# A change to a kernel

A Trainium2 kernel in raw Bass. Each change is traced through the code before it is run; then its result is given, and at the end why.

## The inputs

From the reference program:

~~~python
D_MODEL = 1024
BATCH = 1
SEQ = 256
DEPTH = 2
N_META = 16
D_MIX = D_MODEL
ATTN_WIDTH = D_MIX // 2
CONV_CH = D_MIX - ATTN_WIDTH
N_ATTN_HEADS = 4
V_HEAD_DIM = ATTN_WIDTH // N_ATTN_HEADS
HEAD_DIM = V_HEAD_DIM // 2
QK_WIDTH = N_ATTN_HEADS * 2 * HEAD_DIM
IN_WIDTH = 2 * QK_WIDTH + ATTN_WIDTH + 2 * CONV_CH
CONV_WIDTH = 31
D_FF = -(-8 * D_MODEL // (3 * 256)) * 256
ROPE_THETA = 10000.0
Q_BLOCK = 128
NORM_EPS = 1e-5
DEPTH_2 = 1
GDN_HEADS = 8
GDN_DK = 128
GDN_DV = 128
GDN_CONV = 4
GDN_CHUNK = 64
DIL_PATTERN = ((128, 1), (512, 4), (2048, 16))
DIL_HEADS_PER_GROUP = 4
DIL_HD = 128
DIL_BLOCK = 128
N_EXPERTS = 64
TOP_K = 8
N_GROUPS = 8
TOPK_GROUPS = 4
D_EXPERT = 256
D_SHARED = 256
ROUTE_SCALE = 2.5
MOE_TOKEN_BLOCK = 512
EPS = 1e-6
GDN_QK_W = GDN_HEADS * GDN_DK
GDN_V_W = GDN_HEADS * GDN_DV
N_DIL_GROUPS = len(DIL_PATTERN)
DIL_HEADS = N_DIL_GROUPS * DIL_HEADS_PER_GROUP
DIL_W = DIL_HEADS * DIL_HD
DIL_OUT_W = DIL_HEADS_PER_GROUP * DIL_HD
def setup_inputs(seed=0):
    out = dict(first_inputs(seed))
    for name, value in second_inputs(seed + 1).items():
        if name != "x":
            out[name + "_2"] = value
    return out
def setup_inputs(seed=0):
    import zlib
    import numpy as np
    out = dict(_drawn_inputs(seed))
    spreads = {}
    factors = {'gdn_norm_g_2': 3.454, 'dil_q_norm_g_2': 6.506, 'dil_k_norm_g_2': 4.086}
    for name, (base, spread) in spreads.items():
        noise = np.random.default_rng([zlib.crc32(name.encode()), seed]).standard_normal(out[name].shape)
        drawn = base * np.exp(spread * noise) if base else spread * noise
        out[name] = __import__('jax').numpy.asarray(drawn.astype(out[name].dtype))
    for name, factor in factors.items():
        out[name] = (out[name] * factor).astype(out[name].dtype)
    return out
~~~

## The kernel

This version passes the check below. Parts that the changes do not touch are left out, as marked.

~~~python
from contextlib import ExitStack
import math
import numpy as np
import concourse.bass as bass
from concourse import mybir
ALU = mybir.AluOpType
ACT = mybir.ActivationFunctionType
F32 = mybir.dt.float32
F32R = mybir.dt.float32r
I32 = mybir.dt.int32
BF16 = mybir.dt.bfloat16
AX_X = mybir.AxisListType.X
ds = bass.ds
P = 128
D = 1024
DC = D // P
# ... lines 17 to 19 left out
L = SEQ + META
HEADS = 4
HD = 64
# ... lines 23 to 28 left out
TAIL = 32
EPS1 = 1e-5
UNITS = [(0, 0), (0, 1), (1, 0), (1, 1), (2, 0), (2, 1), "tail", (3, 0), (3, 1)]
# ... lines 32 to 34 left out
BANK = {name: i % 4 for i, name in enumerate(WORK)}
# ... lines 36 to 38 left out
READER |= {n: ("raw_ready", j + 1) for j, n in enumerate(ROT)} | {"r" + n: ("rot_used", j + 1) for j, n in enumerate(ROT)}
# ... lines 40 to 47 left out
DENSE_POS, ADA_POS = ([IN_SLOTS + i for i, kind in enumerate(BEHIND_IN.split()) if (kind == "a") == ada] for ada in (False, True))
assert len(ADA_POS) == ADA_SLOTS and len(DENSE_POS) == PE_SLOTS - IN_SLOTS
T = SEQ
GH = 8
# ... lines 52 to 54 left out
EXPERTS = 64
# ... lines 56 to 63 left out
ORDER = ("K0 K1 K2 K3 Z0 Q0 Q1 Z1 Q2 Q3 Z2 V0 V1 V2 V3 Z3 dq0 dq1 dq2 dk0 dk1 dk2 dv0 dv1 dv2 "
         "eq0 eq1 eq2 ek0 ek1 ek2 ev0 ev1 ev2 G0 G1 G2 G3 G4 G5 G6 G7 UG0 UG1 UD0 UD1 UG2 UG3").split()
CONV = "K0 K1 K2 K3 Q0 Q1 Q2 Q3 V0 V1 V2 V3".split()
TURNS2 = "K0 K1 K2 K3 V0 V1 V2 V3".split()
SUMS = "K0 K1 K2 K3 Q0 Q1 Q2 Q3 dq0 dq1 dq2 dk0 dk1 dk2 eq0 eq1 eq2 ek0 ek1 ek2 y0 y1 y2 y3".split()
DVS = "dv0 dv1 dv2 ev0 ev1 ev2".split()
UP_BANK = {"UG0": 2, "UG1": 3, "UD0": 4, "UD1": 6, "UG2": 0, "UG3": 1}
# ... lines 71 to 74 left out
PLACE = {name: i for i, name in enumerate([*ORDER, *OUTS])}
# ... lines 76 to 84 left out
QMIX, QFFN, QADA, QC, QCW, QGN, QDQ, QDK, QAL, QDT, QRB = np.cumsum([0, 8, 8, 48, 8, 96, 1, 1, 1, 1, 1]).tolist()
# ... lines 86 to 106 left out
def build(nc, args, dbg=None):
    stream, xT, par1, consts, final_g, out = (args[k] for k in ("stream", "xT", "par1", "consts", "final_g", "out"))
    par2_d, consts2, w_ba_d, w_router_d = (args[k] for k in ("par2", "consts2", "w_ba", "w_router"))
# ... lines 110 to 112 left out
    with ExitStack() as ctx:
# ... lines 114 to 134 left out
        causal, tail_mask = cst[:, o_mask:o_mask + P], cst[:, o_mask + P:o_mask + P + TAIL]
        o_tie = o_mask + P + TAIL
# ... lines 137 to 141 left out
        root = sb("root", [P, HEADS, L])
        inv = sb("inv", [P, HEADS, L])
        at = [0]
        def carve(*shape):
            n = int(np.prod(shape))
            v = big[:, at[0]:at[0] + n]
            at[0] += n
            assert at[0] <= 30900, at
            if len(shape) == 2:
                v = v.rearrange("p (a b) -> p a b", a=shape[0])
            if len(shape) == 3:
                v = v.rearrange("p (a b c) -> p a b c", a=shape[0], b=shape[1])
            return v
        sq = carve(DC, L)
        zpad = carve(CC, PAD + L)
        conv = carve(CC, L)
        sgl = carve(CC, L)
        raw = carve(8, L)
        qz = [carve(HEADS, L)]
        kk = carve(HEADS, L)
        vT = carve(HEADS, L)
        V = carve(3, HEADS, P)
        rt1 = carve(2, L)
        rt2 = carve(2, L)
        after_w_in = at[0]
        qz.append(carve(HEADS, L))
        Pr = carve(2, 2, L)
        Pt = carve(2, L)
        A = carve(2, L)
        aT = carve(3, 2, P)
        o_sb = carve(8, P)
        at[0] += 64
        cat = carve(DC, L)
        xc = carve(CC, L)
        lsq = carve(CC, L)
        at[0] += 2 * CC * L
        at[0] += 4 * P
        attn_end = at[0]
        at[0] = attn_end + 2 * SLOT
        aT_tail = carve(3, P)
        o_tail = carve(P)
        dg = carve(3, P)
        at[0] = PAD * CC + 2176 + CC * L
        hff = carve(FC, L)
        sgu = carve(2, L)
        at[0] = 15896
        hnf = carve(DC, L)
        at[0] = attn_end
# ... lines 190 to 194 left out
        ps = ctx.enter_context(nc.psum_tensor("ps", [P, 8, 512], F32))
        par2 = sb("par2", [P, NPAR2])
        w_ba = sb("w_ba", [P, DC, 16])
# ... lines 198 to 209 left out
        hm = hn[:, :, 0:T]
# ... lines 211 to 283 left out
        def sem(name, per_layer=0):
            SEM[name] = ctx.enter_context(nc.semaphore(name))
            COUNT[name] = per_layer
            return SEM[name]
# ... lines 288 to 293 left out
        ring_full = [sem(f"ring_full{j}") for j in range(RING)]
        slot_done = sem("slot_done", PE_SLOTS)
        zeroed = sem("zeroed")
        h_added = sem("h_added", 16)
        par_ready = sem("par_ready", 1)
        sq_ready = sem("sq_ready", 7)
        norm_sum = sem("norm_sum", 2)
        norm_root = sem("norm_root", 2)
        hn_ready = sem("hn_ready", 16)
        lam_step = sem("lam_step", 3)
        even_full = sem("even_full", IN_SLOTS + OUT_SLOTS + 3)
        glu_sig = sem("glu_sig", 4)
        glu_done = sem("glu_done", 4)
        raw_ready = sem("raw_ready", 8)
        rot_full = sem("rot_full", 8)
        rot_used = sem("rot_used", 8)
        qk_ready = sem("qk_ready", 12)
        vT_ready = sem("vT_ready", 4)
        vt_full = sem("vt_full", 4)
        v_ready = sem("v_ready", 8)
        conv_ready = sem("conv_ready", 1)
        q_zeroed = sem("q_zeroed", 2)
        ln_step = sem("ln_step", 8)
        conv_out = sem("conv_out", 1)
        s_full = sem("s_full", 9)
        smax = sem("smax", 9)
        exp_done = sem("exp_done", 18)
        a_ready = sem("a_ready", 9)
        at_full = sem("at_full", 9)
        at_ready = sem("at_ready", 9)
        o_full = sem("o_full", 9)
        o_squared = sem("o_squared", 11)
        ada_loaded = sem("ada_loaded")
        cos_done = sem("cos_done", 8)
        ada_done = sem("ada_done", ADA_SLOTS)
        diag_ready = sem("diag_ready", 9)
        on_full = sem("on_full", 5)
        attn_out = sem("attn_out", 5)
# ... lines 332 to 433 left out
        def W(eng, name, value, l=0):
            eng.wait_ge(SEM[name], l * COUNT[name] + value)
# ... lines 436 to 438 left out
        def of_use(l):
            return slice(META if l >= DEPTH - 1 else 0, L)
# ... lines 441 to 447 left out
        def _(sp):
# ... lines 449 to 453 left out
            sp.dma_start(par2[:, :], par2_d).then_inc(loaded, 16)
            sp.dma_start(w_ba[:, :, :], w_ba_d).then_inc(loaded, 16)
# ... lines 456 to 470 left out
            def blocks_apart():
# ... lines 472 to 474 left out
                for b in range(8):
                    r = slice(16 * b, 16 * b + 16)
                    sp.dma_start(A16[r, :, :], to_blocks[r].rearrange("r q j -> q r j")).then_inc(small_moved, 16)
            def inverses_back():
# ... lines 479 to 482 left out
                for b in range(8):
                    r = slice(16 * b, 16 * b + 16)
                    for i, mat in enumerate((MT, MU)):
# ... lines 486 to 533 left out
        def _(pe):
# ... lines 535 to 551 left out
            def pair(w, rhs, banks, order=range(DC), cols=L, wait=None, even=True):
                for n in range(2):
                    for q, k in enumerate(order):
# ... lines 555 to 567 left out
            for l in range(DEPTH):
# ... lines 569 to 575 left out
                def take(name):
                    i = WORK.index(name)
                    if i >= 4:
                        W(pe, *READER[WORK[i - 4]], l)
                    return ps[:, BANK[name], :]
                def chunk(slot_name, n, name):
                    s = IN_ORDER.index(slot_name)
                    w = weights(s)
                    bank = take(name)
                    for k in range(DC):
                        if slot_name == "glu1" and n == 0:
                            W(pe, "hn_ready", k + 1, l)
                        m = mm(bank[:, 0:L], w[:, k, n, :], hn[:, k, :], start=k == 0, stop=k == DC - 1)
                    m.then_inc((even_full, slot_done)[n], 1)
                def raw_chunk(n, ks):
                    w = weights(0)
                    bank = ps[:, BANK[("v0", "g0")[n]], :]
                    for k in ks:
                        if n == 0:
                            W(pe, "raw_step", k + 1, l)
                        m = mm(bank[:, 0:L], w[:, k, n, :], cat[:, k, :], start=k == 0, stop=k == DC - 1)
                    return m
                def rotate(name):
                    j = ROT.index(name)
                    bank = take("r" + name)
                    W(pe, "raw_ready", j + 1, l)
                    mm(bank[:, 0:L], rot, raw[:, j, :], start=True, stop=True).then_inc(rot_full, 1)
                def turn_v(j):
                    bank = take(f"t{j}")
                    W_alone(pe, "vT_ready", j + 1, l)
                    for t, (k0, kn) in enumerate(KEY_TILES):
                        m = nc.tensor.transpose(bank[0:kn, t * P:t * P + P], vT[:, j, k0:k0 + kn], ident)
                    m.then_inc(vt_full, 1)
                def scores(u):
                    head, t = UNITS[u]
                    keys = (t + 1) * P
                    if u == 0:
                        W(pe, "q_zeroed", 2, l)
                    W(pe, "qk_ready", 3 * head + 3, l)
                    if u >= 2:
                        W(pe, "exp_done", 2 * (u - 3 if u == 8 else u - 1), l)
                    bank = ps[:, 4 + u % 2, 0:2 * keys].rearrange("p (c k) -> p c k", c=2)
                    for c in range(2):
                        mm(bank[:, c, :], qz[c][:, head, t * P:(t + 1) * P], kk[:, head, 0:keys], start=True, stop=False)
                        m = mm(bank[:, c, keys - P:keys], ident, causal, start=False, stop=True)
                    m.then_inc(s_full, 1)
                def tail_scores():
                    W(pe, "qk_ready", 12, l)
                    for c in range(2):
                        bank = take(f"s{c}")
                        for head in range(HEADS):
                            mm(bank[TAIL * head:TAIL * head + TAIL, 0:L], qz[c][:, head, L - TAIL:L], kk[:, head, :],
                               start=True, stop=False, tile_position=(0, TAIL * head))
                        m = mm(bank[:, L - TAIL:L], ident, tail_mask, start=False, stop=True)
                    m.then_inc(s_full, 1)
                def key_tiles(u):
                    return KEY_TILES[0:(3 if UNITS[u] == "tail" else UNITS[u][1] + 1)]
                def turn_probs(u):
                    if u >= 1:
                        W(pe, "at_ready", u, l)
                    W_alone(pe, "a_ready", u + 1, l)
                    for kt, (k0, kn) in enumerate(key_tiles(u)):
                        m = nc.tensor.transpose(ps[0:kn, 6, kt * P:kt * P + P], A[:, u % 2, k0:k0 + kn], ident)
                    m.then_inc(at_full, 1)
                def weigh(u):
                    if u >= 1:
                        W(pe, "o_squared", u, l)
                    W(pe, "at_ready", u + 1, l)
                    tiles = key_tiles(u)
                    for kt, (k0, kn) in enumerate(tiles):
                        if UNITS[u] == "tail":
                            for head in range(HEADS):
                                q = slice(TAIL * head, TAIL * head + TAIL)
                                m = mm(ps[q, 7, 0:P], aT_tail[0:kn, kt, q], V[0:kn, kt, head, :],
                                       start=kt == 0, stop=kt == 2, tile_position=(0, TAIL * head))
                        else:
                            head, t = UNITS[u]
                            W(pe, "v_ready", 2 * head + 2, l)
                            n = u - (u > 6)
                            m = mm(ps[:, 7, 0:P], aT[:, n % 3, kt, :], V[:, kt, head, :], start=kt == 0, stop=kt == t)
                    m.then_inc(o_full, 1)
                def finish(i):
                    bank = (5, 4, 6, 7, 5)[i]
# ... lines 659 to 661 left out
                    for q, u in enumerate(us):
                        W(pe, "diag_ready", u + 1, l)
                        o = o_tail if u == 6 else o_sb[:, u - (u > 6), :]
                        m = mm(ps[:, bank, q * P:q * P + P], o, dg[:, u % 3, :], start=True, stop=True)
# ... lines 666 to 669 left out
                mm(ps[:, 6, 0:2], ones[0:HD, :], small[0:HD, 0:2], start=True, stop=True).then_inc(lam_step, 1)
# ... lines 671 to 712 left out
                bank = take("mu")
                for c in range(CC):
                    m = mm(bank[:, 0:L], ones, conv[:, c, :], start=c == 0, stop=c == CC - 1)
# ... lines 716 to 722 left out
                bank = take("var")
                for c in range(CC):
                    m = mm(bank[:, 0:L], ones, lsq[:, c, :], start=c == 0, stop=c == CC - 1)
# ... lines 726 to 739 left out
                def product(out, w, at_, x, k, first, last):
                    hi, lo = x
                    for i, (a, b) in enumerate(((w[0], hi), (w[1], hi), (w[0], lo))):
# ... lines 743 to 845 left out
            def project(name, start=0, end=16, first=False):
# ... lines 847 to 849 left out
                if i < SPLIT:
                    pairs = [(slot(B2 + i, 0), hm)]
# ... lines 852 to 857 left out
                for q in range(start, end):
# ... lines 859 to 861 left out
                    for j, (w, x_) in enumerate(pairs):
# ... lines 863 to 874 left out
                elif name in CONV:
                    pe.wait_ge(gsq, CONV.index(name) + 1)
                    src = sqd[:, j % 2, :]
                else:
                    pe.wait_ge(gemm_out, at(name) + 1)
                    src = sqd[:, at(name) % 2, :]
                if j >= 1:
                    pe.wait_ge(mroot, j if j <= 14 else j - 1)
                mm(ps[:, sum_bank(j), :], ones, src, start=True, stop=True).then_inc(msum, 1)
            def turn4(bank, src):
                for a in range(2):
                    for t in range(2):
                        m = nc.tensor.transpose(ps[:, bank, (2 * a + t) * P:(2 * a + t + 1) * P],
                                                src[:, a, t * P:(t + 1) * P], ident)
                return m
            def decays():
                for o in range(2):
                    for k in range(DC):
                        m = mm(ps[0:GH, 4, o * T:(o + 1) * T], w_ba[:, k, o * GH:(o + 1) * GH], hm[:, k, :],
                               start=k == 0, stop=k == DC - 1)
                m.then_inc(ba_full, 1)
            def dil_scores(d):
                hs, t = divmod(d, 2)
                pe.wait_ge(mnorm, SUMS.index(("dk2", "ek2")[hs // 2]) + 1)
                if d == 0:
                    pe.wait_ge(oc_out, 4)
                    pe.wait_ge(mroot, 14)
                else:
                    pe.wait_ge(dmask, d)
                x_ = dqk[hs // 2]
                for g in range(DG):
                    e = 3 * (hs % 2) + g
                    m = mm(flat[:, 4 * 512 + g * T:4 * 512 + g * T + (t + 1) * P],
                           x_[:, e, t * P:(t + 1) * P], x_[:, 6 + e, 0:(t + 1) * P], start=True, stop=True)
                m.then_inc(ds_full, 1)
            def dil_turn(d):
# ... lines 911 to 943 left out
            def decay_rows():
                pe.wait_ge(gdiag_ready, 1)
                for o, src in enumerate((gt_[:, 5, :], gt_[:, 0, :])):
# ... lines 947 to 985 left out
            project("Q1")
# ... lines 987 to 992 left out
            square_sum("Q1")
# ... lines 994 to 1026 left out
            def inv_tu(m_):
# ... lines 1028 to 1032 left out
                for hh in heads:
                    c = slice((hh % 4) * P, (hh % 4 + 1) * P)
# ... lines 1035 to 1050 left out
            for b in range(4):
                p, heads = batch(b)
                bank = (6, 7, 2, 3)[b]
# ... lines 1054 to 1057 left out
                for hh in heads:
                    m = mm(ps[:, bank, (hh % 4) * P:(hh % 4 + 1) * P], kbg[:, p, hh, :], MU[:, p, hh, :],
# ... lines 1060 to 1070 left out
            def chunk_out(c, name):
                p, r = c // 2, slice(CHUNK * (c % 2), CHUNK * (c % 2) + CHUNK)
# ... lines 1073 to 1161 left out
            def up_gdn(name):
                i, bank = at(name), UP_BANK[name]
# ... lines 1164 to 1167 left out
                if bank < 2:
                    pe.wait_ge(gemm_out, at("G7") + 1)
                for n in range(2):
                    for k in range(DC):
                        for j, (w, y) in enumerate(((hi, yo_hi), (lo, yo_hi), (hi, yo_lo))):
                            m = mm(ps[:, bank, n * T:(n + 1) * T], w[:, k, n, :], y[:, k, :], start=k + j == 0,
                                   stop=k == DC - 1 and j == 2)
                m.then_inc(slot_done, 1)
            def up_dil(name):
# ... lines 1177 to 1179 left out
                for n in range(4):
                    for k in range(4):
                        for j, (w, y) in enumerate(((hi, yb_hi), (lo, yb_hi), (hi, yb_lo))):
# ... lines 1183 to 1191 left out
            def project_out(name):
                hi, lo = (w.rearrange("p (k n c) -> p k n c", k=8, n=2) for w in both_of(name))
                first = name == "O0"
                for ks in ((range(6), range(6, DC)) if first else (range(DC),)):
                    for n in range(2):
                        for k in ks:
                            if first and n == 0 and k % 2 == 0:
                                W(pe, "xlo_ready", 4 + k // 2, DEPTH)
                            for j, (w, y) in enumerate(((hi, mg_hi), (lo, mg_hi), (hi, mg_lo))):
# ... lines 1201 to 1207 left out
            for t in range(2):
                for k in range(DC):
                    pe.wait_ge(hm_ready, DC + k + 1)
                    m = mm(ps[:, 6, t * EXPERTS:(t + 1) * EXPERTS], hm[:, k, t * P:(t + 1) * P], w_r[:, k, :],
                           start=k == 0, stop=k == DC - 1)
            m.then_inc(router_full, 1)
            for g in range(4):
                for i in range(4):
                    k = 4 * (g % 2) + i
                    m = nc.tensor.transpose(ps[:, (4, 7, 2, 3)[g], i * P:(i + 1) * P],
                                            hm[:, k, (g // 2) * P:(g // 2 + 1) * P], ident)
                m.then_inc(tm_full, 1)
            ET, EJ = divmod(EX0, RING)
            for b in range(2):
                w = slot(EJ + b, ET).rearrange("p (k n c) -> p k n c", k=8, n=2)
                for n in range(2):
                    for k in range(DC):
                        m = mm(ps[:, b, n * T:(n + 1) * T], w[:, k, n, :], hm[:, k, :], start=k == 0, stop=k == DC - 1)
# ... lines 1226 to 1249 left out
            def gather(part):
                for k in range(2 * part, 2 * part + 2):
                    for t in range(2):
                        for i, piece in enumerate(hrow):
# ... lines 1254 to 1256 left out
            def turn_places(q):
                mine = slice(q * P, q * P + P)
# ... lines 1259 to 1263 left out
            def scatter(q, quarters=range(4), last=False):
                for quarter in quarters:
                    for c in range(2 * quarter, 2 * quarter + 2):
                        for i, piece in enumerate((yhi, ylo)):
# ... lines 1268 to 1271 left out
            def two_blocks(out, lhs, ws, **flags):
                for i in range(2):
                    r = slice(BS * i, BS * i + BS)
                    m = mm(out[r], lhs[:, r], ws[i], tile_position=(0, BS * i), **flags)
# ... lines 1276 to 1358 left out
        def _(act):
            f = nc.scalar.activation
            def squares(l):
                cols = of_use(l - 1)
                for i, (a, b) in enumerate(((0, 4), (4, 5), (5, 6), (6, 7), (7, 8))):
# ... lines 1364 to 1366 left out
            def root_of_mean(l, which, eps):
                cols = of_use(l - 1 + which)
                W(act, "norm_sum", which + 1, l)
                f(root[:, 0, cols], ps[:, 7, cols], ACT.Sqrt, bias=eps, scale=1.0 / D).then_inc(norm_root, 1)
            act.wait_ge(x_loaded, 16)
            act.wait_ge(zeroed, 4)
            for l in range(DEPTH):
# ... lines 1374 to 1390 left out
                def gate_out(c):
# ... lines 1392 to 1395 left out
                    f(sgl[:, c, :], work(f"g{c}", L) if c else sgl[:, 0, :], ACT.Sigmoid, bias=par[:, PBG + 4 + c:PBG + 5 + c]).then_inc(glu_sig, 1)
# ... lines 1397 to 1402 left out
                def turned_value_out(j):
                    W(act, "vt_full", j + 1, l)
                    bank = work(f"t{j}", 3 * P).rearrange("p (t e) -> p t e", t=3)
                    f(V[:, 0:2, j, :], bank[:, 0:2, :], ACT.Copy).then_inc(v_ready, 1)
                    f(V[0:META, 2, j, :], bank[0:META, 2, :], ACT.Copy).then_inc(v_ready, 1)
                def exps(u):
# ... lines 1409 to 1411 left out
                    for c in range(2):
                        if UNITS[u] == "tail":
                            keys, src = L, work(f"s{c}", L)
                        else:
                            keys = (UNITS[u][1] + 1) * P
                            src = ps[:, 4 + u % 2, c * keys:(c + 1) * keys]
                        f(Pr[:, u % 2, c, 0:keys], src, ACT.Exp,
                          bias=small[:, 8 + 4 * (u % 2) + c:9 + 4 * (u % 2) + c], scale=HD ** -0.5,
                          accum_out=small[:, 17 + 4 * (u % 2):18 + 4 * (u % 2)] if c else tiny[:, u:u + 1]).then_inc(exp_done, 1)
                def probs_out(u):
                    W(act, "at_full", u + 1, l)
                    bank = ps[:, 6, 0:3 * P].rearrange("p (t q) -> p t q", t=3)
                    if UNITS[u] == "tail":
                        f(aT_tail[0:META, 2, :], bank[0:META, 2, :], ACT.Copy)
                        f(aT_tail[:, 0:2, :], bank[:, 0:2, :], ACT.Copy).then_inc(at_ready, 1)
                    else:
                        n, full = u - (u > 6), UNITS[u][1] + 1
                        f(aT[:, n % 3, 0:full, :], bank[:, 0:full, :], ACT.Copy).then_inc(at_ready, 1)
# ... lines 1430 to 1480 left out
                f(root[:, 1, :], work("var", L), ACT.Sqrt, bias=small[:, 60:61], scale=1.0 / (CC * P)).then_inc(ln_step, 1)
# ... lines 1482 to 1503 left out
                for head in range(HEADS):
                    W(act, "attn_out", 5, l)
                    f(xhi[:, head, kept], cat[:, head, kept], ACT.Copy).then_inc(xhi_ready, 1)
# ... lines 1507 to 1531 left out
            def first_root(i, eps):
                W(act, "norm_sum", i + 1, DEPTH)
                f(root[:, i, 0:T], ps[:, 7 - i, 0:T], ACT.Sqrt, bias=eps, scale=1.0 / D).then_inc(norm_root, 1)
            first_root(0, small[:, 63:64])
            def token_squares():
# ... lines 1537 to 1540 left out
                f(root[:, 0, 0:T], ps[:, 7, 0:T], ACT.Sqrt, bias=e2, scale=1.0 / D).then_inc(norm_root, 1)
            def shift(which, col):
                for c in range(DC):
                    act.wait_ge(hm_scaled, DC * which + c + 1)
                    f(hm[:, c, :], hm[:, c, :], ACT.Identity, bias=mod[:, col + c:col + c + 1]).then_inc(hm_ready, 1)
# ... lines 1546 to 1552 left out
            def head_root(name):
# ... lines 1554 to 1557 left out
                f(root2[:, j % 2, :], ps[:, sum_bank(j), :], ACT.Sqrt, bias=e2, scale=1.0 if name in CONV else 1.0 / P)\
                    .then_inc(mroot, 1)
            def turned_out(full, value, bank, dest, a0, done):
                act.wait_ge(full, value)
                src = ps[:, bank, :].rearrange("p (a t e) -> p a t e", a=2, t=2)
# ... lines 1563 to 1584 left out
            def conv_in(name):
# ... lines 1586 to 1592 left out
                for a in range(2):
                    w = par2[:, tap(name, a, 3):tap(name, a, 3) + 1]
                    m = f(gacc[:, n % 2, a, :], bank_of(name)[:, a * T:(a + 1) * T], ACT.Copy, scale=w)
                m.then_inc(gemm_out, 1)
            def conv_act(name):
                n, i = CONV.index(name), int(name[1])
                act.wait_ge(gconv, n + 1)
                dst = vsg[:, i % 2] if name[0] == "V" else {"K": gk, "Q": gq}[name[0]][:, 2 * i:2 * i + 2, :]
                f(dst, gacc[:, n % 2], ACT.Silu).then_inc(gsilu, 1)
                if name[0] != "V":
                    act.wait_ge(gsilu, n + 1)
                    if n >= 2:
                        act.wait_ge(msum, n - 1)
                    f(sqd[:, n % 2, :], dst.rearrange("p a b -> p (a b)"), ACT.Square).then_inc(gsq, 1)
# ... lines 1607 to 1621 left out
                i = ORDER.index(name)
                if name[1] == "v":
                    to = dV["de".index(name[0])][int(name[2])]
                    f(to, bank_of(name).rearrange("p (t a e) -> p t a e", t=2, a=2), ACT.Copy).then_inc(gemm_out, 1)
                else:
                    e = 2 * int(name[2]) + 6 * (name[1] == "k")
                    f(dqk["de".index(name[0])][:, e:e + 2, :].rearrange("p a b -> p (a b)"), bank_of(name), ACT.Copy).then_inc(chain_a, 1)
                    f(sqd[:, i % 2, :], bank_of(name), ACT.Square).then_inc(gemm_out, 1)
            g8 = region(16512, 4, T)
            def decays_first():
                act.wait_ge(ba_full, 1)
                CA = [0]
                def alink(ins):
                    CA[0] += 1
                    ins.then_inc(chain_a, 1)
                    act.wait_ge(chain_a, CA[0])
                alink(f(g8[0:GH, 0, :], ps[0:GH, 4, 0:T], ACT.Sigmoid))
                alink(f(g8[0:GH, 1, :], ps[0:GH, 4, T:2 * T], ACT.Identity, bias=par2[0:GH, QDT:QDT + 1]))
                alink(f(g8[0:GH, 2, :], g8[0:GH, 1, :], ACT.Abs))
                alink(f(g8[0:GH, 3, :], g8[0:GH, 2, :], ACT.Exp, scale=-1.0))
                f(small[0:GH, 48:49], par2[0:GH, QAL:QAL + 1], ACT.Exp).then_inc(gate_a, 1)
            def dil_exps(d):
                hs, t = divmod(d, 2)
                act.wait_ge(dmax, d + 1)
                o = 16 * (d % 2)
                for g in range(DG):
                    f(dS[:, d % 2, g, 0:(t + 1) * P], dS[:, d % 2, g, 0:(t + 1) * P], ACT.Exp, scale=P ** -0.5,
                      bias=tiny[:, o + g:o + g + 1], accum_out=tiny[:, o + 4 + g:o + 5 + g]).then_inc(dexp, 1)
                f(tiny[:, o + 8:o + 11], tiny[:, o:o + 3], ACT.Exp, scale=-1.0, bias=tiny[:, o + 3:o + 4]).then_inc(dexp, 1)
            def dil_probs_out(d):
                t = d % 2
                act.wait_ge(dtp, d + 1)
                src = flat[:, 6 * 512:6 * 512 + 768].rearrange("p (g k q) -> p g k q", g=3, k=2)
                dst = dpT[:, d % 2].rearrange("p (g k) q -> p g k q", g=3)
# ... lines 1656 to 1662 left out
            conv_act("K0")
            conv_in("K1")
            conv_act("K1")
            decays_first()
            conv_in("K2")
            head_root("K0")
            conv_act("K2")
            conv_in("K3")
            head_root("K1")
            conv_act("K3")
            act.wait_ge(gate_v1, 1)
            f(gt_[0:GH, 2, :], gt_[0:GH, 1, :], ACT.Ln).then_inc(gate_a, 1)
            z_out(0)
            head_root("K2")
            conv_in("Q0")
            head_root("K3")
            conv_act("Q0")
            kv_out("K0")
            conv_in("Q1")
            kv_out("K1")
            conv_act("Q1")
            act.wait_ge(gb_full, 1)
            f(tiny[:, 32:64], ps[:, 5, 0:32], ACT.Copy).then_inc(gb_out, 1)
            act.wait_ge(gb_full, 2)
            f(GB[:, :, :].rearrange("p a b -> p (a b)"), flat[:, 4 * 512:8 * 512], ACT.Copy).then_inc(gb_out, 1)
            z_out(1)
            head_root("Q0")
            kv_out("K2")
            conv_in("Q2")
            head_root("Q1")
            kv_out("K3")
            conv_act("Q2")
            act.wait_ge(d_built, 4)
            f(MA[:, :, :, :], MA[:, :, :, :], ACT.Exp).then_inc(d_exp, 1)
            conv_in("Q3")
            conv_act("Q3")
            act.wait_ge(d_built, 8)
            f(MB[:, :, :, :], MB[:, :, :, :], ACT.Exp).then_inc(d_exp, 1)
            act.wait_ge(d_cols, 1)
# ... lines 1702 to 1708 left out
            conv_act("V0")
# ... lines 1710 to 1713 left out
            conv_act("V1")
            conv_act("V2")
            conv_in("V3")
            kv_out("V1")
            f(hm_hi[:, :, :], hm, ACT.Copy).then_inc(xhi_ready, 1)
            conv_act("V3")
# ... lines 1720 to 1740 left out
            def gate_out(j):
                landed(f"G{j}")
                dst = (sga if j < 4 else sgb)[:, 2 * (j % 4):2 * (j % 4) + 2, :]
                f(dst.rearrange("p a b -> p (a b)"), bank_of(f"G{j}"), ACT.Sigmoid).then_inc(gemm_out, 1)
# ... lines 1745 to 1869 left out
            f(rt[:, 0, :], ps[:, 6, 0:P], ACT.Sigmoid).then_inc(router_act, 1)
# ... lines 1871 to 1881 left out
            def places_out(p, q):
                act.wait_ge(t_full, p + 1)
                f(STr[:, q, :], ps[:, 1, 0:T], ACT.Copy)
                for i in range(2):
                    r = slice(BS * i, BS * i + BS)
# ... lines 1887 to 1919 left out
        def _(dve):
# ... lines 1921 to 1949 left out
            for l in range(DEPTH):
# ... lines 1951 to 1955 left out
                v.tensor_tensor(small[0:HD, 0:2], par[0:HD, PLAM:PLAM + 4:2], par[0:HD, PLAM + 1:PLAM + 4:2], ALU.mult)\
# ... lines 1957 to 1981 left out
                            Chain.n += 1
                            last_tap[c] = Chain.n
                def glu(c):
                    if c == 0:
                        dve.wait_ge(slot_done, l * PE_SLOTS + 1)
                        v.tensor_tensor(sgl[:, 0, :], ps[:, BANK["g0"], 0:L], inv[:, 0, :], ALU.mult).then_inc(raw_step, 1)
                        v.tensor_tensor(xc[:, 0, :], ps[:, BANK["v0"], 0:L], inv[:, 0, :], ALU.mult).then_inc(raw_step, 1)
                        W(dve, "raw_step", DC + 2, l)
                    W(dve, "glu_sig", c + 1, l)
                    v.scalar_tensor_tensor(zpad[:, c, PAD:], ps[:, BANK[f"v{c}"], 0:L] if c else xc[:, 0, :], par[:, PBG + c:PBG + c + 1],
                                           sgl[:, c, :], ALU.add, ALU.mult).then_inc(glu_done, 1)
                    W(dve, "glu_done", c + 1, l)
                def with_sin(name):
                    j, head = ROT.index(name), int(name[1])
                    W(dve, "rot_full", j + 1, l)
                    if j >= 2:
                        W(dve, "qk_ready", 3 * (j // 2) - 1 + j % 2, l)
                    v.tensor_tensor(rt2[:, j % 2, :], ps[:, BANK["r" + name], 0:L], sin, ALU.mult).then_inc(rot_used, 1)
                    W(dve, "rot_used", j + 1, l)
                    W(dve, "cos_done", j + 1, l)
                    if name[0] == "k":
                        v.tensor_tensor(kk[:, head, :], rt1[:, j % 2, :], rt2[:, j % 2, :], ALU.add).then_inc(qk_ready, 1)
                    else:
                        for c in range(2):
                            r = slice(64 * c, 64 * c + 64)
                            v.tensor_tensor(qz[c][r, head, :], rt1[r, j % 2, :], rt2[r, j % 2, :], ALU.add).then_inc(qk_ready, 1)
                def maxima(u):
                    W(dve, "s_full", u + 1, l)
                    if u >= 2:
                        W(dve, "exp_done", 2 * (u - 1), l)
                    mx = small[:, 24 + 4 * (u % 2):26 + 4 * (u % 2)]
                    if UNITS[u] == "tail":
                        for c in range(2):
                            link(v.tensor_reduce(mx[:, c:c + 1], ps[:, BANK[f"s{c}"], 0:L], AX_X, ALU.max))
                    else:
                        keys = (UNITS[u][1] + 1) * P
                        link(v.tensor_reduce(mx, ps[:, 4 + u % 2, 0:2 * keys].rearrange("p (c k) -> p c k", c=2), AX_X, ALU.max))
                    v.tensor_scalar(small[:, 8 + 4 * (u % 2):10 + 4 * (u % 2)], mx, -HD ** -0.5, None, ALU.mult).then_inc(smax, 1)
                def difference(u):
                    keys = L if UNITS[u] == "tail" else (UNITS[u][1] + 1) * P
                    W(dve, "exp_done", 2 * (u + 1), l)
                    o = 32 + 4 * (u % 2)
# ... lines 2024 to 2028 left out
                    v.scalar_tensor_tensor(A[:, u % 2, 0:keys], Pr[:, u % 2, 1, 0:keys], small[:, o + 1:o + 2],
                                           Pr[:, u % 2, 0, 0:keys], ALU.mult, ALU.add).then_inc(a_ready, 1)
# ... lines 2031 to 2042 left out
                def after_weights(d):
                    for u, at_ in enumerate(ADA_POS):
# ... lines 2045 to 2123 left out
                def head_in(i):
                    W(dve, "on_full", i + 1, l)
                    bank = (5, 4, 6, 7, 5)[i]
                    if i < HEADS:
                        to, src = cat[:, i, 0:2 * P], ps[:, bank, 0:2 * P]
                    else:
                        to = cat[:, 0:HEADS, 2 * P:L]
                        src = ps[:, bank, 0:P].rearrange("p (a b) -> p a b", a=HEADS)[:, :, TAIL - META:TAIL]
# ... lines 2132 to 2136 left out
                for head in range(HEADS):
                    W(dve, "xhi_ready", head + 2, l)
                    v.tensor_tensor(cat_lo[:, head, kept], cat[:, head, kept], xhi[:, head, kept], ALU.subtract).then_inc(xlo_ready, 1)
# ... lines 2140 to 2198 left out
            link(v.tensor_tensor(mod[:, :], mod[:, :], par2[:, QADA:QADA + 48], ALU.add))
            for o, g in ((0, QMIX), (24, QFFN)):
                link(v.scalar_tensor_tensor(mod[:, o + 8:o + 16], mod[:, o + 8:o + 16], 1.0, par2[:, g:g + DC],
# ... lines 2202 to 2204 left out
            def scale_tokens(which, root_n, col):
                W(dve, "norm_root", root_n, DEPTH)
                link(v.reciprocal(inv[:, 0, 0:T], root[:, 0, 0:T]))
                for c in range(DC):
                    v.scalar_tensor_tensor(hm[:, c, :], x[:, c, :], mod[:, col + c:col + c + 1], inv[:, 0, 0:T],
# ... lines 2210 to 2225 left out
            def dil_norm(name):
                e, g = 2 * int(name[2]) + 6 * (name[1] == "k"), (QDQ, QDK)[name[1] == "k"]
                head_norm(name, dqk["de".index(name[0])][:, e:e + 2, :], par2[:, g:g + 1])
            def y_norm(b):
                y = yo[:, 2 * b:2 * b + 2, :]
                head_norm(f"y{b}", y, par2[:, QGN:QGN + 1])
                dve.wait_ge(mnorm, SUMS.index(f"y{b}") + 1)
                v.tensor_tensor(y, y, zs[:, 2 * b:2 * b + 2, :], ALU.mult).then_inc(ya_ready, 1)
            v.memset(gpad[:, :, :, 0:3], 0.0).then_inc(padded, 1)
            dve.wait_ge(loaded2, 16)
            def dil_mask(d):
                hs, t = divmod(d, 2)
                keys = (t + 1) * P
# ... lines 2239 to 2242 left out
                src = flat[:, 4 * 512:4 * 512 + 768].rearrange("p (g k) -> p g k", g=3)[:, :, 0:keys]
                k0 = (KD0, KD1)[t]
                mask = c2[:, k0:k0 + 3 * keys].rearrange("p (g k) -> p g k", g=3)
                s_ = dS[:, d % 2, :, 0:keys]
# ... lines 2247 to 2251 left out
            def dil_weights(d):
                hs, t = divmod(d, 2)
                keys = (t + 1) * P
# ... lines 2255 to 2260 left out
                s_ = dS[:, d % 2, :, 0:keys]
                c_ = tiny[:, q + 8:q + 11].rearrange("p (g a) -> p g a", a=1).to_broadcast([P, 3, keys])
                v.tensor_tensor(s_, s_, c_, ALU.mult).then_inc(dcoef, 1)
            def short_conv(name):
# ... lines 2265 to 2268 left out
                for k in range(3):
                    for a in range(2):
                        w = par2[:, tap(name, a, k):tap(name, a, k) + 1]
# ... lines 2272 to 2279 left out
            g8 = region(16512, 4, T)
            R = lambda i: gt_[0:GH, i, :]
            def decays_second():
                dve.wait_ge(gate_a, 1)
                v.tensor_scalar(R(1), g8[0:GH, 3, :], 1.0, None, ALU.add).then_inc(gate_v1, 1)
                dve.wait_ge(gate_v1, 1)
                link(v.tensor_copy(R(0), g8[0:GH, 0, :]))
                link(v.tensor_scalar(R(3), R(1), -1.0, None, ALU.add))
                link(v.tensor_tensor(R(3), g8[0:GH, 3, :], R(3), ALU.subtract))
                link(v.reciprocal(R(4), R(1)))
                link(v.tensor_tensor(R(3), R(3), R(4), ALU.mult))
                link(v.tensor_scalar(R(4), g8[0:GH, 1, :], 0.0, None, ALU.max))
                link(v.tensor_tensor(R(3), R(3), R(4), ALU.add))
            def decays_third():
# ... lines 2294 to 2296 left out
                for c in range(4):
                    cc = slice(c * CHUNK, (c + 1) * CHUNK)
# ... lines 2299 to 2302 left out
            def last_decays():
                dve.wait_ge(gb_out, 2)
                for p in range(2):
                    for hf in range(2):
                        r = slice(64 * hf, 64 * hf + 64)
# ... lines 2308 to 2337 left out
            short_conv("Q1")
# ... lines 2339 to 2341 left out
            gdn_norm("Q1")
# ... lines 2343 to 2379 left out
            v.tensor_tensor(hm_lo, hm, hm_hi[:, :, :], ALU.subtract).then_inc(xlo_ready, 1)
# ... lines 2381 to 2398 left out
            def value_rest(c):
                p, r = c // 2, slice(CHUNK * (c % 2), CHUNK * (c % 2) + CHUNK)
# ... lines 2401 to 2455 left out
            low_of("G0")
            dil_mask(4)
            low_of("G1")
            dil_weights(4)
            low_of("G2")
            y_norm(0)
            dil_mask(5)
            low_of("G3")
            dil_weights(5)
            low_of("G4")
            y_norm(1)
            dil_mask(6)
            low_of("G5")
            dil_weights(6)
            y_norm(2)
            low_of("G6")
            y_norm(3)
            dil_mask(7)
            low_of("G7")
            dil_weights(7)
            low_of("UG0")
            W(dve, "xhi_ready", 2, DEPTH)
            v.tensor_tensor(yo_lo[:, :, :], yo, yo_hi[:, :, :], ALU.subtract).then_inc(xlo_ready, 1)
            low_of("UG1")
            W(dve, "xhi_ready", 3, DEPTH)
            v.tensor_tensor(yb_lo[:, :, :], yb, yb_hi[:, :, :], ALU.subtract).then_inc(xlo_ready, 1)
            def times_gdn(j):
                name = f"UG{j}"
                dve.wait_ge(slot_done, B2 + ORDER.index(name) + 1 - BY_ADA)
                d = sga[:, 2 * j:2 * j + 2, :].rearrange("p a b -> p (a b)")
                link(v.tensor_tensor(d, d, ps[:, UP_BANK[name], :], ALU.mult))
            def times_dil(m_):
                name = f"UD{m_}"
                dve.wait_ge(slot_done, B2 + ORDER.index(name) + 1 - BY_ADA)
                d = sgb[:, 4 * m_:4 * m_ + 4, :].rearrange("p a b -> p (a b)")
                v.tensor_tensor(d, d, flat[:, 512 * UP_BANK[name]:512 * UP_BANK[name] + 1024], ALU.mult).then_inc(up_out, 1)
# ... lines 2492 to 2510 left out
            def merged_low(j):
                W(dve, "xhi_ready", 4 + j, DEPTH)
                d = slice(2 * j, 2 * j + 2)
# ... lines 2514 to 2535 left out
            bias = par2[:, QRB:QRB + EXPERTS].rearrange("p (a b) -> p a b", a=1).to_broadcast([P, 2, EXPERTS])
# ... lines 2537 to 2541 left out
            link(v.tensor_tensor(sel, sc, bias, ALU.add))
# ... lines 2543 to 2576 left out
            for g in range(4):
                dve.wait_ge(tm_hi, g + 1)
                o = slice((g % 2) * 512, (g % 2 + 1) * 512)
# ... lines 2580 to 2583 left out
            def places(quad):
                for t in range(2):
                    for i in range(4):
                        c = slice(4 * quad + i, 4 * quad + i + 1) if isinstance(quad, int) else ds(4 * quad + i, 1)
# ... lines 2588 to 2590 left out
                c = slice(4 * quad, 4 * quad + 4) if isinstance(quad, int) else ds(4 * quad, 4)
# ... lines 2592 to 2608 left out
            X = slice(0, EXPERTS)
# ... lines 2610 to 2629 left out
            def pair_on_dve(quad, q, last=False):
# ... lines 2631 to 2636 left out
                for half in range(2):
                    o = slice(half * 512, half * 512 + 512)
# ... lines 2639 to 2643 left out
            dve.wait_ge(count_ready, 2)
            quads_n = dve.value_load(lint[0:1, NOV:NOV + 1], min_val=1, max_val=NOV // 4 - 1)
            with dve.Fori(0, quads_n) as t:
                for q in range(2):
                    pair_on_dve(FIXED + t, q)
            for q in range(2):
                pair_on_dve(FIXED + quads_n, q, last=True)
            for c in range(DC):
                if c % 2 == 0:
                    dve.wait_ge(acc_full, c // 2 + 1)
                v.scalar_tensor_tensor(x[:, c, :], flat[:, 2048 + c * T:2048 + (c + 1) * T], mod[:, 40 + c:41 + c], x[:, c, :],
                                       ALU.mult, ALU.add).then_inc(x_ready, 1)
        @block.gpsimd
        def _(pool):
            for l in range(DEPTH):
                W_alone(pool, "h_added", 1, l)
                for c in range(2):
                    r = slice(64 * (1 - c), 64 * (1 - c) + 64)
                    nc.gpsimd.memset(qz[c][r, :, :], 0.0).then_inc(q_zeroed, 1)
                W(pool, "q_zeroed", 2, l)
                for j in range(len(ROT)):
                    W(pool, "raw_ready", j + 1, l)
                    if j >= 2:
                        W(pool, "qk_ready", 3 * (j // 2) - 1 + j % 2, l)
                    nc.gpsimd.tensor_tensor(rt1[:, j % 2, :], raw[:, j, :], cos, ALU.mult).then_inc(cos_done, 1)
            tt = nc.gpsimd.tensor_tensor
            lev = [c2[:, KLEV + P * s_:KLEV + P * (s_ + 1)].rearrange("p (a b) -> p a b", a=1).to_broadcast([P, 4, P])
                   for s_ in range(3)]
            def col(o, p):
                return tiny[:, o + GH * p:o + GH * p + GH].rearrange("p (a b) -> p a b", b=1).to_broadcast([P, GH, P])
            pool.wait_ge(loaded2, 16)
            low = c2[:, KLOW:KLOW + P].rearrange("p (a b) -> p a b", a=1).to_broadcast([P, GH, P])
            up = c2[:, KUP:KUP + P].rearrange("p (a b) -> p a b", a=1).to_broadcast([P, GH, P])
            pool.wait_ge(gb_out, 2)
            for p in range(2):
                tt(MA[:, p], low, GB[:, :, p * P:(p + 1) * P], ALU.subtract).then_inc(d_built, 1)
            for p in range(2):
                pool.wait_ge(d_built, p + 1)
                tt(MA[:, p], MA[:, p], col(32, p), ALU.add).then_inc(d_built, 1)
            for p in range(2):
# ... lines 2684 to 2707 left out
def first_block_stream(x):
    parts = []
    for l in range(DEPTH):
# ... lines 2711 to 2718 left out
        for half in range(2):
            for g in range(6):
                part = v[4 * g:4 * g + 4, :, 4 * half:4 * half + 4, :].transpose(1, 0, 2, 3).reshape(P, -1)
                dense.append(np.concatenate([part, np.zeros((P, SLOT - part.shape[1]), np.float32)], 1)[None])
# ... lines 2723 to 2728 left out
def layer_params(x, l):
    lam = np.zeros((P, 4), np.float32)
    for i, k in enumerate(("lam_q1", "lam_k1", "lam_q2", "lam_k2")):
        lam[:HD, i] = x[k][l]
# ... lines 2733 to 2739 left out
def constants():
    rot = np.zeros((P, P), np.float32)
    for b in range(0, P, HD):
        for d in range(HD // 2):
            rot[b + HD // 2 + d, b + d] = -1.0
            rot[b + d, b + HD // 2 + d] = 1.0
    inv = np.float32(10000.0) ** (-np.arange(0, HD, 2, dtype=np.float32) / np.float32(HD))
# ... lines 2747 to 2750 left out
    tail = np.where(np.arange(TAIL)[None, :] <= i % TAIL, 0.0, -1e30)
# ... lines 2752 to 2754 left out
def constants2():
    i, j = np.arange(P)[:, None], np.arange(P)[None, :]
    parts = []
    for t in range(2):
        q, k = t * P + np.arange(P)[:, None], np.arange((t + 1) * P)[None, :]
        for window, dil in WINDOW_DILATION:
            d = q - k
            parts.append(np.where((d >= 0) & (d % dil == 0) & (d // dil <= window // dil), 0.0, NEG))
    parts.append(((i // 16 == j // 16) & (i > j)) * 1.0)
    for s in (16, 32):
        parts.append(((i // (2 * s) == j // (2 * s)) & (i % (2 * s) >= s) & (j % (2 * s) < s)) * 1.0)
    same = i // CHUNK == j // CHUNK
    parts.append(np.where(same & (i >= j), 0.0, NEG))
    parts.append(np.where(same & (j >= i), 0.0, NEG))
# ... lines 2769 to 2771 left out
    before = (i < np.arange(P)[None, :]) * 1.0
# ... lines 2773 to 2776 left out
def second_block_stream(x):
# ... lines 2778 to 2782 left out
    for name in ORDER:
# ... lines 2784 to 2791 left out
        elif name[:2] == "UD":
            parts.append(v[:, :, 4 * i:4 * i + 4, :].transpose(1, 0, 2, 3).reshape(1, P, SLOT))
# ... lines 2794 to 2798 left out
    parts.append(d.reshape(2, P, D).transpose(1, 0, 2).reshape(1, P, SLOT))
    for e in range(EXPERTS):
        g, u, d = (x[f"w_exp_{k}_2"][0, e] for k in ("gate", "up", "down"))
        both = np.concatenate([g.reshape(2, 4, P, T), u.reshape(2, 4, P, T)], 3)
        parts += list(both.transpose(0, 2, 1, 3).reshape(2, 1, P, SLOT))
        parts.append(d.reshape(2, P, D).transpose(1, 0, 2).reshape(1, P, SLOT))
# ... lines 2805 to 2814 left out
def lay_out(x):
    tokens = np.concatenate([x["meta_tokens"], x["x"][0]], 0)
    return {
        "stream": np.concatenate(first_block_stream(x) + second_block_stream(x), 0),
        "par2": params2(x),
# ... lines 2820 to 2822 left out
        "w_ba": x["w_in_2"][0][:, 4096:4112].reshape(DC, P, 16).transpose(1, 0, 2),
# ... lines 2824 to 2839 left out
~~~

## The check

Each version is built for the chip and then run in the instruction-level simulator with its race detector on. The run must end, and the outputs must be finite and agree with the reference within bounds. A version can fail by a data race, a semaphore race, a deadlock, NaN or inf, wrong values, a read of memory that it has not written, or a refusal by the build. The simulator fills memory that was never written with NaN and refuses most reads of bytes that still belong to an earlier tile.

## Change 1, to the kernel above

~~~diff
--- before.py
+++ after.py
@@ -157,14 +157,14 @@
         conv = carve(CC, L)
         sgl = carve(CC, L)
         raw = carve(8, L)
-        qz = [carve(HEADS, L)]
+        qz = carve(HEADS, L)
         kk = carve(HEADS, L)
         vT = carve(HEADS, L)
         V = carve(3, HEADS, P)
         rt1 = carve(2, L)
         rt2 = carve(2, L)
         after_w_in = at[0]
-        qz.append(carve(HEADS, L))
+        carve(HEADS, L)
         Pr = carve(2, 2, L)
         Pt = carve(2, L)
         A = carve(2, L)
@@ -307,12 +307,11 @@
         raw_ready = sem("raw_ready", 8)
         rot_full = sem("rot_full", 8)
         rot_used = sem("rot_used", 8)
-        qk_ready = sem("qk_ready", 12)
+        qk_ready = sem("qk_ready", 8)
         vT_ready = sem("vT_ready", 4)
         vt_full = sem("vt_full", 4)
         v_ready = sem("v_ready", 8)
         conv_ready = sem("conv_ready", 1)
-        q_zeroed = sem("q_zeroed", 2)
         ln_step = sem("ln_step", 8)
         conv_out = sem("conv_out", 1)
         s_full = sem("s_full", 9)
@@ -609,23 +608,23 @@
                 def scores(u):
                     head, t = UNITS[u]
                     keys = (t + 1) * P
-                    if u == 0:
-                        W(pe, "q_zeroed", 2, l)
-                    W(pe, "qk_ready", 3 * head + 3, l)
+                    W(pe, "qk_ready", 2 * head + 2, l)
                     if u >= 2:
                         W(pe, "exp_done", 2 * (u - 3 if u == 8 else u - 1), l)
                     bank = ps[:, 4 + u % 2, 0:2 * keys].rearrange("p (c k) -> p c k", c=2)
                     for c in range(2):
-                        mm(bank[:, c, :], qz[c][:, head, t * P:(t + 1) * P], kk[:, head, 0:keys], start=True, stop=False)
+                        r = slice(HD * c, HD * c + HD)
+                        mm(bank[:, c, :], qz[r, head, t * P:(t + 1) * P], kk[r, head, 0:keys], start=True, stop=False,
+                           tile_position=(HD * c, 0))
                         m = mm(bank[:, c, keys - P:keys], ident, causal, start=False, stop=True)
                     m.then_inc(s_full, 1)
                 def tail_scores():
-                    W(pe, "qk_ready", 12, l)
+                    W(pe, "qk_ready", 8, l)
                     for c in range(2):
-                        bank = take(f"s{c}")
+                        bank, r = take(f"s{c}"), slice(HD * c, HD * c + HD)
                         for head in range(HEADS):
-                            mm(bank[TAIL * head:TAIL * head + TAIL, 0:L], qz[c][:, head, L - TAIL:L], kk[:, head, :],
-                               start=True, stop=False, tile_position=(0, TAIL * head))
+                            mm(bank[TAIL * head:TAIL * head + TAIL, 0:L], qz[r, head, L - TAIL:L], kk[r, head, :],
+                               start=True, stop=False, tile_position=(HD * c, TAIL * head))
                         m = mm(bank[:, L - TAIL:L], ident, tail_mask, start=False, stop=True)
                     m.then_inc(s_full, 1)
                 def key_tiles(u):
@@ -1995,16 +1994,14 @@
                     j, head = ROT.index(name), int(name[1])
                     W(dve, "rot_full", j + 1, l)
                     if j >= 2:
-                        W(dve, "qk_ready", 3 * (j // 2) - 1 + j % 2, l)
+                        W(dve, "qk_ready", j - 1, l)
                     v.tensor_tensor(rt2[:, j % 2, :], ps[:, BANK["r" + name], 0:L], sin, ALU.mult).then_inc(rot_used, 1)
                     W(dve, "rot_used", j + 1, l)
                     W(dve, "cos_done", j + 1, l)
                     if name[0] == "k":
                         v.tensor_tensor(kk[:, head, :], rt1[:, j % 2, :], rt2[:, j % 2, :], ALU.add).then_inc(qk_ready, 1)
                     else:
-                        for c in range(2):
-                            r = slice(64 * c, 64 * c + 64)
-                            v.tensor_tensor(qz[c][r, head, :], rt1[r, j % 2, :], rt2[r, j % 2, :], ALU.add).then_inc(qk_ready, 1)
+                        v.tensor_tensor(qz[:, head, :], rt1[:, j % 2, :], rt2[:, j % 2, :], ALU.add).then_inc(qk_ready, 1)
                 def maxima(u):
                     W(dve, "s_full", u + 1, l)
                     if u >= 2:
@@ -2657,14 +2654,10 @@
         def _(pool):
             for l in range(DEPTH):
                 W_alone(pool, "h_added", 1, l)
-                for c in range(2):
-                    r = slice(64 * (1 - c), 64 * (1 - c) + 64)
-                    nc.gpsimd.memset(qz[c][r, :, :], 0.0).then_inc(q_zeroed, 1)
-                W(pool, "q_zeroed", 2, l)
                 for j in range(len(ROT)):
                     W(pool, "raw_ready", j + 1, l)
                     if j >= 2:
-                        W(pool, "qk_ready", 3 * (j // 2) - 1 + j % 2, l)
+                        W(pool, "qk_ready", j - 1, l)
                     nc.gpsimd.tensor_tensor(rt1[:, j % 2, :], raw[:, j, :], cos, ALU.mult).then_inc(cos_done, 1)
             tt = nc.gpsimd.tensor_tensor
             lev = [c2[:, KLEV + P * s_:KLEV + P * (s_ + 1)].rearrange("p (a b) -> p a b", a=1).to_broadcast([P, 4, P])
~~~

### Trace

1. Hunks in order.
- Carving: `qz` becomes one `[P, HEADS, L]` region. The second region is still carved but unnamed, so no offset moves.
- Semaphores: `qk_ready` goes from 12 to 8 per layer; `q_zeroed` is dropped.
- PE `scores`: waits `qk_ready >= 2*head+2`. The score matmuls contract 64 partitions, `r = 64c..64c+64`, at `tile_position=(64c, 0)`, into bank `4 + u % 2`.
- PE `tail_scores`: waits 8, uses the same slices at `tile_position=(64c, 32*head)`, banks `s0` and `s1`.
- DVE `with_sin`: the reuse wait becomes `j - 1`; one full-partition add writes `qz[:, head, :]`.
- Pool: the memsets and the `q_zeroed` wait go; the reuse wait becomes `j - 1`.

2. Counts of `qk_ready`. `ROT` is left out. The old waits give its pattern: `3*(j//2) - 1 + j%2` is 2 at j=2, 3 at j=3, 5 at j=4 and 9 at j=7. These must be the counts after step j-2. A q step gave 2 increments and a k step 1, so the order q0,k0,q1,k1,... gives running totals 2,3,5,6,8,9,11,12. That matches, and so does `3*head+3`. Now each step gives 1, so the total after step j-2 is j-1: 1 at j=2, 3 at j=4, 6 at j=7. After head h both q and k are done at 2h+2: 2, 4, 6, 8. The tail needs 8. Layer 1 adds `l * COUNT` = 8, equal to the eight increments of layer 0. All increments come from DVE instructions. The diff converts four waits: in `scores`, `tail_scores`, `with_sin` and the Pool loop. No printed line holds another. Every wait is reachable.

3. Values. Formerly `qz[c]` held half c of q with zeros in the other half, so the 128-row contraction equalled the dot product over partitions 64c..64c+63. The new matmul contracts exactly those rows of `qz` and `kk`. The sum is the same. `qz[:, head, :]` is written on all 128 partitions and all L columns by the add, before PE passes `2*head+2`, so no read needs the removed zeros.

4. Operands. `qz[r]` and `kk[r]` both start at partition 64c, and the tile row is 64c. The output starts at partition 0 in `scores` and at `32*head` in the tail, matching the tile column. The Trainium skill, "TensorE: Matmul & The Clock Gate", requires the tile position to equal those start partitions, at 0/32/64/96; (0,0), (64,0) and (64,96) satisfy it. The DVE add has both inputs starting at partition 0. Each operand is legal on these rules.

5. Removed memsets and their waits. Did `W(pe, "q_zeroed", 2, l)` order anything else? It tied PE to Pool, which had passed `h_added` 1. Pool keeps `W_alone(pool, "h_added", 1, l)`. The DVE write of `qz` waits `cos_done >= j+1`, raised by Pool after that wait, and PE waits on `qk_ready` after that write. So the chain `h_added` → Pool → `cos_done` → DVE → `qk_ready` → PE still covers the overlay of `qz` by `hff` from the previous layer. The unnamed region is no longer written by the memsets or the q adds. Whether a left-out line reads those bytes under another name is not printed. Pool's multiplies write `rt1[:, j % 2]`, with reuse guarded by `qk_ready >= j-1`, as step 2 computed.

6. The tail's banks. `BANK = i % 4` over `WORK`, and `take("s0")`, `take("s1")` are separate names. `WORK` is left out; the exps read `work("s0")` and `work("s1")` as separate L-wide sources from column 0, so they cannot be live in one bank. Within one c all four matmuls use the row tile 64c and differ in column tile. The skill allows different column tiles in one bank. Rows 0-63 write one bank and rows 64-127 the other, so the two row tiles do not meet here.

7. The banks of `scores`. Run u=0: head 0, t=0, keys=128, `bank = ps[:, 4, 0:256]`. The PE stream is:
 (a) rows 0-63, tile (0,0), into bank 4 columns 0:128, `start=True`;
 (b) `ident`, `causal`, all 128 rows, columns 0:128;
 (c) rows 64-127, tile (64,0), bank 4 columns 128:256, `start=True`;
 (d) the mask matmul on columns 128:256.
For u=1: keys=256, bank 5, columns 0:256 and 256:512. For u=8: bank 4 again with t=1. Both c always share one bank, and each output covers all 128 partitions, so all four quadrants.

The written bits behave as before: (c) clears the bank's bits after (b) has added, and (d) adds onto the columns that (c) set. Values are unaffected by that.

Is (a) against (c) ordered? (a) and (c) are writes from different row tiles of one tiling into the same bank and quadrants. The Trainium skill, "PSUM — Partial Sum Buffer", states that different row tiles cannot access the same bank at the same time, that the ISA does not prevent it, and that software must synchronise them; such pairs were measured to raise the collision error. In the loop `for c in range(2):` there is no `then_inc` on (a) or (b) and no wait before (c). The only increment is `m.then_inc(s_full, 1)` on (d).

Does (b) separate them? It uses all 128 rows and sits between them in the queue. The TensorE page says matmuls start and end in program order, yet shows tiled matmuls overlapping, and says the drain of one overlaps the fill of the next. In-order start and end therefore do not give disjoint write windows. No semaphore makes (c) wait for the completion of (a), and (b) against (c) is itself a pair with different row tiling on one bank. Whether a full-array matmul acts as a fence, the Trainium skill does not say. In the passing code all four matmuls used the full rows, so queue order sufficed; the change removes that property.

8. Remaining places. `maxima` and `exps` still read bank `4 + u % 2` after `s_full`, and the `exp_done` reuse wait is unchanged. In the tail, the mask matmul follows row-tiled writes to its bank and must add onto them, with no wait between; that is a second, weaker instance of the same kind, met later at u=6.

9. Weighing. Counts, values, initialisation and operand rules close in steps 2 to 6. The open fault is step 7: two row tiles write bank 4 in `scores(0)` of layer 0 with nothing but queue order between them, and the pattern recurs in all eight ordinary units of each layer. It is present on every schedule and comes before any output is formed. The doubt is whether the intervening full-row mask matmul counts as separation; if it does, the version computes correct values and passes. The forecast is a PSUM bank conflict, reported as a data race at matmul (c).

Verdict before the run: it fails with a data race (chance of passing: 42 in 100).

### Result

The version failed with a data race.

~~~text
PsumBankConflict: PSUM bank conflict (core 0): PE WRITE(ps) and the earlier PE WRITE(ps) both use PSUM bank 4, partitions 0-31, and nothing orders them: the earlier instruction is PE instruction #111 and engine PE is only synchronized with PE instructions through #99. PSUM collision: two Tensor Engine matmuls from different row tiles (stationary operands at SBUF partitions 0 and 64, tiling mode 64x128) write the same PSUM bank quadrant (partitions 0-127 and 0-127) without ordering. The PE array runs different row tiles of one tiling mode concurrently; on trn2 this is NRT error 1004 (PSUM_COLLISION) at 4 or more fp32 columns per matmul and silently wrong sums at 1-2 columns.
Prior Instruction I-971 :  PE Matmult wait:S[qk_ready]>=2 out=[dt.float32@ps_set+2048:[[4096, 128], [1, 128]]] in=[dt.float32@big_set+8824:[[30900, 64], [1, 128]], dt.float32@big_set+7736:[[30900, 64], [1, 128]]] start_tensor_calc=True stop_tensor_calc=False tile_size=(64, 128) tile_position=(0, 0) 
Current Instruction I-973 :  PE Matmult out=[dt.float32@ps_set+2176:[[4096, 128], [1, 128]]] in=[dt.float32@big_set+1986424:[[30900, 64], [1, 128]], dt.float32@big_set+1985336:[[30900, 64], [1, 128]]] start_tensor_calc=True stop_tensor_calc=False tile_size=(64, 128) tile_position=(64, 0) 
~~~

## Trying a fix

Step 7 of the trace found this fault. Prior I-971, #111, is `mm` for c=0 at tile (0, 0); current I-973 is c=1 at (64, 0), both in bank 4 of `ps`. PE is synchronized only through #99, so the repair supplies a completion wait before c=1.

~~~diff
--- before.py
+++ after.py
@@ -315,4 +315,5 @@
         ln_step = sem("ln_step", 8)
         conv_out = sem("conv_out", 1)
+        half_scored = sem("half_scored", 8)
         s_full = sem("s_full", 9)
         smax = sem("smax", 9)
@@ -615,7 +616,11 @@
                     for c in range(2):
                         r = slice(HD * c, HD * c + HD)
+                        if c == 1:
+                            W(pe, "half_scored", u - (u > 6) + 1, l)
                         mm(bank[:, c, :], qz[r, head, t * P:(t + 1) * P], kk[r, head, 0:keys], start=True, stop=False,
                            tile_position=(HD * c, 0))
                         m = mm(bank[:, c, keys - P:keys], ident, causal, start=False, stop=True)
+                        if c == 0:
+                            m.then_inc(half_scored, 1)
                     m.then_inc(s_full, 1)
                 def tail_scores():
~~~

The c=0 mask matmul now signals `half_scored`, and c=1 waits for it. Matmuls complete in order, so the first row tile has finished too. The eight ordinary units give waits 1 to 8, with 8 added in layer 1; the tail uses none, having one row tile per bank. The semaphore takes the place of `q_zeroed`. The remaining risks are the 64-row, 32-column tiles of `tail_scores`, not yet reached, and a left-out reader of the unnamed region. Chance of passing: 85 in 100.

The patched version passed the check.

The run confirms that the wait before c=1 closes the fault and that no second one hides behind it in this check; the patched version was not run on a chip. The patch cures the fault: c=1 starts only after c=0 and its mask matmul have completed. It gives up any overlap of the two score matmuls in the eight ordinary units. The half-row contraction stays, and `tail_scores` passed unedited.

## Why change 1 failed

The rule that decides the case is in the message and in the Trainium skill, "PSUM — Partial Sum Buffer": different row tiles of one tiling mode must not write one bank quadrant unless software orders them. Before the change the same bank layout was protected by full-row matmuls in `scores`, for which queue order is enough.

The skill reports error 1004 on trn2 from 4 fp32 columns, and these outputs have 128. Whether the full-row mask matmul in between would keep the writes apart on a chip is not settled here.

The trace in hindsight. Step 7 decided it, naming bank 4, unit 0 and the pair (a), (c). Its doubt is settled for the checker only: the mask matmul does not order them.

Step 8 is false in its last clause: "instance of the same kind, met later at u=6". A full-row matmul after a 64-row one is a different tiling mode. The same pattern occurs at u=0, (a) then (b), where the failing run did not stop, and the patched version passed with it in both `scores` and `tail_scores`. Step 7 errs the same way when it counts (b) against (c) as a further pair: the rule in the message covers row tiles of one tiling mode.

Steps 2, 5 and 6 rested on left-out lines (`ROT`, `W_alone`, `WORK`). The patched version keeps the counts, the removed memsets and the tail's banks of those steps, and it ran to the end with values within bounds.

To carry over. When a change replaces full-row matmuls by row tiles (`tile_position` with different rows), list the PSUM bank and quadrants each tile writes. For any two writes that share a bank and quadrant and come from different row tiles of one tiling mode, look for a wait or an explicit drain that orders them. For such a pair queue order, even with a full-row matmul in between, does not satisfy the check.
